# A change to a kernel

A Trainium2 kernel in raw Bass. Each change is traced through the code before it is run; then its result is given, and at the end why.

## The inputs

From the reference program:

~~~python
D_MODEL = 1024
BATCH = 1
SEQ = 256
DEPTH = 1
CHUNK = 64
N_META = 16
Q_BLOCK = 128
EPS = 1e-6
GLA_HEADS = 4
GLA_DK = 64
GLA_DV = 128
GLA_GATE_RANK = 16
GLA_TAU = 16.0
GLA_QK = GLA_HEADS * GLA_DK
GLA_VW = GLA_HEADS * GLA_DV
MLA_HEADS = 4
MLA_Q_RANK = 256
MLA_KV_RANK = 128
MLA_NOPE = 128
MLA_ROPE = 64
MLA_V = 128
MLA_OUT = MLA_HEADS * MLA_V
ROPE_BASE = 10000.0
D_MIX = GLA_VW + MLA_OUT
IN_WIDTHS = (GLA_QK, GLA_QK, GLA_VW, GLA_VW, GLA_GATE_RANK, MLA_Q_RANK, MLA_KV_RANK, MLA_ROPE)
D_IN = sum(IN_WIDTHS)
N_GROUPS = 8
EXPERTS_PER_GROUP = 8
N_EXPERTS = N_GROUPS * EXPERTS_PER_GROUP
TOP_K = 2
D_EXPERT = 512
MOE_BLOCK = 128
DEPTH_2 = 2
N_MEM = 256
N_MIXERS = 2
D_MIX_2 = D_MODEL
XA_HEADS = 4
XA_HEAD_DIM = D_MODEL // 16
D_XA = XA_HEADS * XA_HEAD_DIM
D_TOK = D_MIX_2 - D_XA
CONV_WIDTH = 3
ML_HEADS = 4
ML_HEAD_DIM = D_TOK // ML_HEADS
ML_CHUNK = 64
QK_CONV_WIDTH = 4
D_FF = 256 * int(math.ceil(8 * D_MODEL / 3 / 256))
LN_EPS = 1e-5
def setup_inputs(seed=0):
    out = dict(first_inputs(seed))
    for name, value in second_inputs(seed + 1).items():
        if name != "x":
            out[name + "_2"] = value
    return out
def setup_inputs(seed=0):
    import zlib
    import numpy as np
    out = dict(_drawn_inputs(seed))
    spreads = {}
    factors = {'gla_out_norm': 17.936,
     'mla_q_norm': 5.203,
     'mla_kv_norm': 6.314,
     'router_group_b': 33.719,
     'router_expert_b': 21.985,
     'head_norm_g_2': 29.938,
     'gla_b_a': 3.688,
     'ffn_norm': 7.242}
    for name, (base, spread) in spreads.items():
        noise = np.random.default_rng([zlib.crc32(name.encode()), seed]).standard_normal(out[name].shape)
        drawn = base * np.exp(spread * noise) if base else spread * noise
        out[name] = __import__('jax').numpy.asarray(drawn.astype(out[name].dtype))
    for name, factor in factors.items():
        out[name] = (out[name] * factor).astype(out[name].dtype)
    return out
~~~

## The kernel

This version passes the check below. Parts that the changes do not touch are left out, as marked.

~~~python
import numpy as np
from contextlib import ExitStack
import concourse.bass as bass
from concourse import mybir
F32 = mybir.dt.float32
I32 = mybir.dt.int32
ALU = mybir.AluOpType
ACT = mybir.ActivationFunctionType
AX = mybir.AxisListType
P = 128
D = 1024
KD = D // P
S = 256
TT = S // P
META = 16
# ... lines 16 to 21 left out
GH, DK, DV = 4, 64, 128
# ... lines 23 to 28 left out
NG, EG, NE, DE = 8, 8, 64, 512
SLOT = 32
FAR = 65536.0
QUAD = P // SLOT
# ... lines 33 to 36 left out
OVER_QUADS = -(-OVER_BLOCKS // QUAD)
OVER_AT = QUADS // 2
SLOTS = 8
XCHUNKS = 3 * NE
XH, XD = 4, 64
NM = 256
# ... lines 43 to 51 left out
        self.sem, self.n = sem, 0
# ... lines 53 to 65 left out
def mid(ap, n):
    return ap.unsqueeze(2).broadcast_to([ap.shape[0], ap.shape[1], n])
def rep(ap, n):
    return ap.unsqueeze(1).broadcast_to([ap.shape[0], n, ap.shape[1]])
# ... lines 70 to 73 left out
def expert_chunk(K, c):
    q, j = divmod(c, 3 * QUAD)
    if c >= XCHUNKS - QUAD:
        return K.dram["expert_w_down"][0, QUAD * q:QUAD * (q + 1)].rearrange("e (p k) n -> p e k n", p=P)[:, :, 2 * (j % 2):2 * (j % 2) + 2, 512 * (j % QUAD // 2):512 * (j % QUAD // 2 + 1)]
    return K.dram[("expert_w_gate", "expert_w_up", "expert_w_down")[j // QUAD]][0, QUAD * q + j % QUAD].rearrange("(p k) n -> p (k n)", p=P)
# ... lines 79 to 103 stand in the diff
            sem("f_a_" + n) for n in ("norm", "proj", "gla", "mla", "mem", "route"))
        self.v_u, self.v_ut, self.v_gla, self.v_mla, self.v_route = (sem("f_v_" + n) for n in ("u", "ut", "gla", "mla", "route"))
    def sync(self, sp):
        K, M, Y, ld, dram = self.K, self.M, self.Y, self.ld, self.dram
        w_in = dram["w_in"][0].rearrange("(k p) n -> p k n", p=P)
        wqb = dram["mla_w_qb"][0].rearrange("(k p) (h n) -> k p h n", p=P, h=MH)
        def params(dst, src):
            sp.dma_start(dst, src).then_inc(ld["params"], 16)
        for t in range(TT):
            sp.dma_start(K.h[:, t, :], dram["x"][0, t * P:(t + 1) * P, :]).then_inc(ld[f"x{t}"], 16)
        sp.dma_start(M.Wa[:, :, 0:ROPE], w_in[:, :, C_KR:C_KR + ROPE]).then_inc(ld["a"], 16)
        sp.dma_start(M.Wa[:, :, ROPE:ROPE + RANK], w_in[:, :, C_A:C_A + RANK]).then_inc(ld["a"], 16)
        sp.dma_start(M.Wlat[:, :, :], w_in[:, :, C_QL:C_QL + QR + KVR]).then_inc(ld["lat"], 16)
        sp.dma_start(M.Wk[:, :, :], w_in[:, :, C_K:C_K + GH * DK]).then_inc(ld["k"], 16)
        sp.dma_start(M.Wq[:, :, :], w_in[:, :, C_Q:C_Q + GH * DK]).then_inc(ld["q"], 16)
        sp.dma_start(M.Wv[:, :, :], w_in[:, :, C_V:C_V + GH * DV]).then_inc(ld["v"], 16)
# ... lines 120 to 124 left out
        for half in range(2):
            lo = half * ROPE
            for dst, src in ((slice(META, L), slice(0, S)), (slice(0, META), slice(S, L))):
                params(M.cos[lo:lo + ROPE, dst], dram["rope_cos"][:, src])
# ... lines 129 to 136 stand in the diff
        sp.wait_ge(self.turned, 4)
        sp.dma_start(Y.mem[:, :, :], dram["mem_2"][0].rearrange("(t p) d -> p t d", p=P)).then_inc(ld["mem"], 16)
        sp.dma_start(K.wout[:, :, :], dram["w_out"][0].rearrange("(k p) n -> p k n", p=P)).then_inc(ld["out"], 16)
        sp.wait_ge(self.proj, PROJ["r"])
# ... lines 141 to 161 stand in the diff
        us = M.uT[:, :, META:L]
        def group(o, lhs, rhs):
            for k in range(KD):
                i = pe.matmul(o, lhs(k), rhs(k), start=(k == 0), stop=(k == KD - 1))
            return i
        pe.wait_ge(self.made, 1)
# ... lines 168 to 181 left out
        pe.wait_ge(ld["a"], 32)
        pe.wait_ge(self.v_ut, 5)
        group(ps[0:ROPE + RANK, 5, 0:L], lambda k: M.Wa[:, k, :], lambda k: uS[:, k, :]).then_inc(self.proj, 1)
        pe.wait_ge(ld["lat"], 16)
        group(ps[:, 6, 0:L], lambda k: M.Wlat[:, k, QR:QR + KVR], lambda k: uS[:, k, :]).then_inc(self.proj, 1)
# ... lines 187 to 281 left out
        def scores(qt, bank, n):
            for hh in range(MH):
# ... lines 284 to 288 left out
                if hh % 2:
                    i.then_inc(self.mla, 1)
        pe.wait_ge(self.a_mem, 4)
        pe.wait_ge(self.made, 4)
        scores(0, lambda hh: (6 + hh // 2, (hh % 2) * S), META + P)
        pe.wait_ge(self.a_gla, A_GLA["att"])
        pe.wait_ge(self.a_gla, A_GLA["r"])
# ... lines 296 to 306 stand in the diff
        for t in range(TT):
            for hh in range(GH):
# ... lines 309 to 315 left out
        for qt in range(TT):
# ... lines 317 to 322 left out
            i.then_inc(self.mla, 1)
# ... lines 324 to 339 left out
        i.then_inc(self.mla, 1)
        pe.wait_ge(ld["out"], 16)
        pe.wait_ge(self.v_gla, V_GLA["y"])
# ... lines 343 to 387 stand in the diff
        elif q == 3:
            for k in range(KD):
                i = pe.matmul(ps[:, 7, 0:NM], Y.wk00[:, k, :], Y.memT[:, k, :], start=(k == 0), stop=(k == KD - 1))
# ... lines 391 to 395 left out
        i.then_inc(self.mem, 1)
    def blocks(self, pe):
        K, M, ps = self.K, self.M, self.ps
        pe.wait_ge(self.v_route, V_ROUTE["cmp"])
        pe.matmul(ps[0:1, 7, 0:OVER_QUADS * QUAD], K.ones[0:NE, 0:1], M.cmp[:, :], start=True, stop=True).then_inc(self.route, 1)
    def scalar(self, a):
        K, M, Y, ps, ld, dram = self.K, self.M, self.Y, self.ps, self.ld, self.dram
        def copy(dst, src, sem, **kw):
            a.activation(dst, src, ACT.Copy, **kw).then_inc(sem, 1)
        two = lambda b, n: ps[:, b:b + 2, 0:n]
        a.dma_start(M.hM[:, :], dram["meta_tokens"]).then_inc(ld["meta"], 16)
        a.dma_start(M.mixg[:, :], dram["mix_norm"][0].rearrange("(k p) -> p k", p=P), allow_slow_non_contiguous=True).then_inc(ld["meta"], 16)
        a.wait_ge(self.shown, 1)
# ... lines 409 to 411 left out
        for t in range(TT):
            a.wait_ge(ld[f"x{t}"], 16)
# ... lines 414 to 418 left out
        small = ((M.wa2[:, :], dram["gla_w_a2"][0]), (M.ba[:, :], dram["gla_b_a"][0].rearrange("(n p) -> p n", p=P)),
# ... lines 420 to 422 left out
        for dst, src in small:
# ... lines 424 to 465 left out
        for half in range(2):
# ... lines 467 to 491 left out
        a.wait_ge(self.mla, MLA["pt0"])
        a.wait_ge(self.made, 5)
        copy(M.pTa[:, :, 0:P], ps[:, 6, :].rearrange("p (h t) -> p h t", h=MH), self.a_mla)
        copy(M.pTm[0:META, :, 0:P], ps[0:META, 7, :].rearrange("p (h t) -> p h t", h=MH), self.a_mla)
        a.wait_ge(self.mla, MLA["pt1"])
# ... lines 497 to 503 left out
        for n in range(2):
            a.activation(M.rinv[:, 2 * n:2 * n + 2, :], M.rinv[:, 2 * n:2 * n + 2, :], ACT.Exp, scale=-0.5).then_inc(self.a_gla, 1)
# ... lines 506 to 512 stand in the diff
        for t in range(TT):
# ... lines 514 to 526 stand in the diff
        if q == 3:
            i = a.activation(K.memk[:, 0, 0, :], ps[:, 7, 0:NM], ACT.Copy)
        elif q == 1:
# ... lines 530 to 533 left out
    def vector(self, v):
        K, M, ps, ld = self.K, self.M, self.ps, self.ld
        c = lambda i: K.vc(v, i)
        G8 = lambda ap, n: ap.unsqueeze(2).broadcast_to([P, TT, n])
        natural = lambda t, b: ps[:, 2 * t + b, :].rearrange("p (k n) -> p k n", k=4)
# ... lines 539 to 542 left out
        v.memset(K.eps[:, 0:1], EPS).then_inc(self.shown, 1)
        for t in range(TT):
            v.wait_ge(self.a_norm, t + 1)
            c(v.reciprocal(M.rs[:, t:t + 1], M.rs[:, t:t + 1]))
            v.tensor_scalar(K.u[:, t, :], K.h[:, t, :], M.rs[:, t:t + 1], None, ALU.mult).then_inc(self.v_u, 1)
        v.wait_ge(self.a_norm, 3)
        c(v.reciprocal(M.rsM[:, :], M.rsM[:, :]))
        v.tensor_scalar(M.uM[:, :], M.hM[:, :], M.rsM[:, :], None, ALU.mult).then_inc(self.v_u, 1)
# ... lines 551 to 619 left out
        def highest(n, src):
            v.wait_ge(self.mla, MLA["s0"] + n)
# ... lines 622 to 637 left out
        v.wait_ge(self.masked, 3)
# ... lines 639 to 642 left out
        for n in range(2):
            v.wait_ge(self.a_gla, A_GLA["rinv"] + n)
# ... lines 645 to 669 stand in the diff
        def first_hot(out, val, top):
            c(v.tensor_tensor(M.tmp8[:, :, :], val, G8(top, EG), ALU.is_ge))
# ... lines 672 to 679 left out
        c(v.tensor_reduce(M.m1[:, :], M.sel[:, :, :], AX.X, ALU.max))
        first_hot(M.h1[:, :, :], M.sel[:, :, :], M.m1[:, :])
        c(v.scalar_tensor_tensor(out=M.sel[:, :, :], in0=M.h1[:, :, :], scalar=-BIG, in1=M.sel[:, :, :], op0=ALU.mult, op1=ALU.add))
# ... lines 683 to 693 stand in the diff
        c(v.tensor_tensor(M.t0[:, :], M.t0[:, :], M.gp[:, :], ALU.mult))
        c(v.reciprocal(K.gate[:, 0, :], M.t0[:, :]))
        c(v.tensor_tensor(K.gate[:, 1, :], K.gate[:, 0, :], M.ee[:, :], ALU.mult))
# ... lines 697 to 704 stand in the diff
                          ALU.subtract))
    def marked(self, v, pos, slot):
        K, M = self.K, self.M
        at = [M.gtm[:, 0:2 * TT * NE // (RANKS - 1) + 1, :].rearrange("p e r -> p (e r)")[:, n * TT * NE:(n + 1) * TT * NE]
# ... lines 709 to 713 left out
            i = v.tensor_reduce(slot[:, n, :], at[n], AX.X, ALU.add)
        K.vc(v, i)
# ... lines 716 to 721 stand in the diff
        c(v.tensor_tensor(M.nb[:, :], M.ends[:, :], M.nb[:, :], ALU.subtract))
        v.tensor_copy(K.table[:, OVER_QUADS * QUAD:OVER_QUADS * QUAD + 1], M.ends[0:1, NE - 1:NE])
        c(v.scalar_tensor_tensor(out=M.nb[:, :], in0=M.nb[:, :], scalar=float(SLOT), in1=M.off[:, :], op0=ALU.mult, op1=ALU.add))
        c(v.scalar_tensor_tensor(out=M.e64[:, :, :], in0=M.hot[:, :, :], scalar=1.0 / FAR, in1=rep(M.nb[:, :], TT), op0=ALU.mult, op1=ALU.mult))
        c(v.tensor_tensor(M.pos[:, :, :], M.pos[:, :, :], M.e64[:, :, :], ALU.add))
        self.marked(v, M.pos, K.slot)
        c(v.tensor_scalar(K.slot[:, :, :], K.slot[:, :, :], float(-NE * SLOT), None, ALU.add))
        c(v.tensor_tensor(M.e64[0:NE, 0, :], M.ends[0:NE, :], K.ident[0:NE, 0:NE], ALU.mult))
        c(v.tensor_reduce(M.ecol[:, :], M.e64[0:NE, 0, :], AX.X, ALU.add))
        v.tensor_scalar(M.cmp[:, :], K.iota[0:NE, 0:OVER_QUADS * QUAD], M.ecol[:, 0:1], None, ALU.is_ge).then_inc(self.v_route, 1)
    def table(self, v):
        K, M, ps = self.K, self.M, self.ps
        v.wait_ge(self.route, ROUTE["be"])
        v.tensor_scalar(K.table[:, 0:OVER_QUADS * QUAD], ps[0:1, 7, 0:OVER_QUADS * QUAD], float(NE - 1), None, ALU.min).then_inc(self.v_route, 1)
    def gpsimd(self, g):
        K, M = self.K, self.M
        K.pc(g, g.memset(K.ident[:, :], 0.0))
        g.affine_select(out=K.ident[:, :], in_=K.ident[:, :], compare_op=ALU.not_equal, fill=1.0, base=0, pattern=[[-1, P]],
                        channel_multiplier=1).then_inc(self.made, 1)
        g.wait_ge(self.made, 1)
# ... lines 742 to 754 left out
        K.pc(g, g.affine_select(out=K.earlier[:, :], in_=K.ones[:, :], compare_op=ALU.is_gt, fill=0.0, base=0, pattern=[[1, P]],
                                channel_multiplier=-1))
# ... lines 757 to 790 left out
class Experts:
    def __init__(self, K, E, N, X, front):
        sem = K.sem
        self.front = front
        self.K, self.E, self.N, self.X, self.nc, self.ps = K, E, N, X, K.nc, K.ps
        self.spent = sem("e_spent")
# ... lines 797 to 802 left out
        self.half = [sem(f"e_half{n}") for n in range(QUAD)]
# ... lines 804 to 813 left out
    def sync(self, sp):
        K, E = self.K, self.E
        src = [K.dram["expert_w_" + kind][0].rearrange("e (p k) n -> e p (k n)", p=P) for kind in ("gate", "up", "down")]
        for c in range(SLOTS, XCHUNKS):
# ... lines 818 to 831 left out
            dst = E.W[:, c % SLOTS, :]
            if c < 2 * SLOTS:
                if c % QUAD == 0:
                    for x in range(2):
                        sp.wait_ge(self.early, 2 * QUAD * (c // QUAD - 2) + QUAD * (x + 1))
                        for n in range(c, c + QUAD):
                            sp.dma_start(E.W[:, n % SLOTS, x * D:(x + 1) * D], expert_chunk(K, n)[:, x * D:(x + 1) * D])\
                              .then_inc(E.arrived[n % SLOTS], 16)
                sp.wait_ge(self.spent, c - SLOTS + 1)
                sp.dma_start(dst[:, 2 * D:4 * D], expert_chunk(K, c)[:, 2 * D:4 * D]).then_inc(E.arrived[c % SLOTS], 16)
                continue
            if c < XCHUNKS - QUAD:
                if c % QUAD == 0:
                    sp.wait_ge(self.spent, c - SLOTS + QUAD)
                    sp.dma_start(E.W[:, c % SLOTS:c % SLOTS + QUAD, :], expert_four(K, c)).then_inc(E.arrived[c % SLOTS], 16)
            else:
                sp.wait_ge(self.spent, c - SLOTS + 1)
                dst = dst.rearrange("p (e k n) -> p e k n", e=QUAD, k=2)
                for k in range(2):
                    sp.dma_start(dst[:, :, k, :], expert_chunk(K, c)[:, :, k, :]).then_inc(self.half[c % QUAD] if k else E.arrived[c % SLOTS], 16)
    def tensor(self, pe):
        K, E, N, ps = self.K, self.E, self.N, self.ps
        def gather(sem=None):
# ... lines 855 to 860 left out
            return i
        def turn_mix():
# ... lines 863 to 869 stand in the diff
                for j in range(QUAD):
                    i = pe.matmul(ps[SLOT * j:SLOT * (j + 1), b, :], E.xT[:, x, k, SLOT * j:SLOT * (j + 1)],
# ... lines 872 to 877 stand in the diff
                for c in range(2):
                    for j in range(QUAD):
                        i = pe.matmul(ps[SLOT * j:SLOT * (j + 1), 2 + c, :], E.hT[:, f, SLOT * j:SLOT * (j + 1)],
                                      E.W[:, slot0 + j, f * D + c * 512:f * D + (c + 1) * 512], start=(f == 0), stop=(f == 3))
            return i
        def out_of_slice(c, m, f2):
            w = E.W[:, c % SLOTS, :].rearrange("p (e k n) -> p e k n", e=QUAD, k=2)
            for k in range(2):
                if k == 0:
                    pe.wait_ge(E.arrived[c % SLOTS], 16 * (c // SLOTS + 3) if c % QUAD == 0 else 80)
                else:
                    pe.wait_ge(self.half[c % QUAD], 16)
# ... lines 890 to 892 left out
            i.then_inc(self.spent, 1)
# ... lines 894 to 905 left out
        def pick(q):
            if q == 0:
                pe.wait_ge(self.front.a_route, 4)
            pe.wait_ge(self.select, q + 1)
            if q >= 2:
                pe.wait_ge(self.summed, TT * (q - 1))
# ... lines 912 to 917 stand in the diff
            pe.wait_ge(E.arrived[c % SLOTS], 16 * (c // SLOTS + 1 + 2 * (c >= SLOTS)))
        def wait_four(c):
            for n in range(QUAD if c < 2 * SLOTS else 1):
                wait_chunk(c + n)
        pick(0)
# ... lines 923 to 931 stand in the diff
                self.front.late_memory(pe, q)
            if q == 0:
                self.front.blocks(pe)
            if q == 4:
                pe.wait_ge(self.ld_ln, 80)
                pe.wait_ge(self.front.v_route, V_ROUTE["table"])
                pe.transpose(ps[:, 7, 0:104], N.lnr[:, :], K.ident[0:104, 0:104])
                pe.transpose(ps[:, 7, 104:170], N.cqr[:, :], K.ident[0:66, 0:66]).then_inc(self.ln_mm, 1)
            wait_four(at + QUAD)
            into(1, (at + QUAD) % SLOTS, q % 2, first=(q == 0)).then_inc(self.spent, QUAD)
# ... lines 942 to 944 left out
            if q < QUADS - 1:
                wait_four(at + 2 * QUAD)
                out_of((at + 2 * QUAD) % SLOTS).then_inc(self.spent, QUAD)
            else:
                pe.wait_ge(self.mix_out, QUADS)
# ... lines 950 to 986 left out
    def scalar(self, a):
        K, E, N, ps, dram = self.K, self.E, self.N, self.ps, self.K.dram
        def mix_copy(x):
            return a.activation(E.mixT[:, x, :, :], ps[:, 6, 0:TT * P].rearrange("p (t n) -> p t n", t=TT), ACT.Copy)
        def mix_out(q):
# ... lines 992 to 1035 left out
        K, E, N, ps = self.K, self.E, self.N, self.ps
# ... lines 1037 to 1049 left out
        K, E, N, ps = self.K, self.E, self.N, self.ps
# ... lines 1051 to 1133 left out
RING = 8
FPOS = 3 * NFC
AT_CONV = FPOS
AT_FFN = [0, FPOS + 14, 2 * FPOS + 14, 3 * FPOS + 31]
# ... lines 1138 to 1152 left out
def whole(K, M, E, N, X, Y, out):
    nc, ps, sem, dram, h = K.nc, K.ps, K.sem, K.dram, K.h
# ... lines 1155 to 1157 left out
    arrived = [sem(f"s_arrived{n}") for n in range(RING)]
# ... lines 1159 to 1162 left out
    front = Front(K, M, E, Y)
    moe = Experts(K, E, N, X, front)
    W = X.ring
# ... lines 1166 to 1174 left out
    E, QE = CW - 1, QW - 1
# ... lines 1176 to 1188 left out
    with nc.Block() as block:
# ... lines 1190 to 1227 left out
        def _(pe):
# ... lines 1229 to 1244 left out
            def ffn(n, j):
                at, t0, t1 = AT_FFN[n], slice(0, P), slice(P, S)
# ... lines 1247 to 1328 left out
            def group(i, bank):
                wait_chunk(pe, i)
                for f2 in range(2):
                    for k in range(KD):
                        mm = pe.matmul(ps[:, bank, f2 * S:(f2 + 1) * S], w8(i)[:, k, f2 * P:(f2 + 1) * P], N.xT[:, k, :],
                                       start=(k == 0), stop=(k == KD - 1))
                mm.then_inc(s["spent"], 1)
# ... lines 1336 to 1400 left out
                tile_group(at, 0, 1).then_inc(s["spent"], 1)
                tile_group(at + 1, 1, 1).then_inc(s["spent"], 1)
# ... lines 1403 to 1423 left out
            def lstm():
# ... lines 1425 to 1438 left out
                tile_group(at, 1, 1).then_inc(s["spent"], 1)
                tile_group(at + 1, 2, 1).then_inc(s["spent"], 1)
# ... lines 1441 to 1482 left out
                for st in range(TT):
                    for hh in range(HH):
                        A = PART[hh][0]
# ... lines 1486 to 1528 left out
        def _(a):
# ... lines 1530 to 1541 left out
            def spread(j, t):
                a.wait_ge(s["turned"], 4 * j + 2 * t + 2)
                for k in range(4):
                    src = ps[:, turned_at(j, t) + 1, k * P:(k + 1) * P]
                    dst = N.xT[:, 4 + k, t * P:(t + 1) * P]
                    if j:
                        i = a.activation(dst, src, ACT.Identity, scale=gT(j, 4 + k), bias=bT(j, 4 + k))
                    else:
                        i = a.activation(dst, src, ACT.Copy, scale=gT(j, 4 + k))
                i.then_inc(s["xt_a"], 1)
# ... lines 1552 to 1637 left out
        def _(v):
# ... lines 1639 to 1655 left out
            def spread(j, t):
                v.wait_ge(s["turned"], 4 * j + 2 * t + 1)
                for k in range(4):
                    src = ps[:, turned_at(j, t), k * P:(k + 1) * P]
                    dst = N.xT[:, k, t * P:(t + 1) * P]
                    if j:
                        i = v.tensor_scalar(dst, src, gT(j, k), bT(j, k), ALU.mult, ALU.add)
                    else:
                        i = v.tensor_scalar(dst, src, gT(j, k), None, ALU.mult)
                i.then_inc(s["xt_v"], 1)
# ... lines 1666 to 1683 left out
            def merged(n, j, scale, last):
                add = lambda t, m, x: K.vc.mark(v.scalar_tensor_tensor(out=h[:, t, m * 512:(m + 1) * 512], in0=x, scalar=scale,
# ... lines 1686 to 1747 left out
            def weight_sums(n, x):
# ... lines 1749 to 1757 left out
                if x < 2 * NFC:
                    o, w = o.rearrange("p j (k f) -> p j k f", k=4), w8(i)
                    a11, a12, a21, a22 = w[:, 0:4, 0:P], w[:, 4:8, 0:P], w[:, 0:4, P:FC], w[:, 4:8, P:FC]
                    first = K.vc.mark(v.tensor_tensor(o[:, 0], a21, a22, ALU.add))
# ... lines 1762 to 1765 left out
                else:
                    w = w2(i)
                    b11, b12, b21, b22 = w[:, 0, 0:512], w[:, 0, 512:D], w[:, 1, 0:512], w[:, 1, 512:D]
                    first = K.vc.mark(v.tensor_tensor(o[:, 0], b12, b11, ALU.subtract))
# ... lines 1770 to 1773 left out
            def token_sums(n, j):
# ... lines 1775 to 1777 left out
                first = K.vc.mark(v.tensor_tensor(N.xs[:, 0], b12, b11, ALU.subtract))
# ... lines 1779 to 1782 left out
            def ffn(n, j):
                at = AT_FFN[n]
                def post(cc):
# ... lines 1786 to 1796 left out
                    one = N.p1[:, cc % 2, :, :]
# ... lines 1798 to 1810 left out
                def hidden_sums(cc):
# ... lines 1812 to 1815 left out
                    first = K.vc.mark(v.tensor_tensor(o[:, 0], x[:, 1], x[:, 3], ALU.add))
# ... lines 1817 to 2015 left out
def place(nc, into, prefix, at, end, **shapes):
    for name, (shape, dt) in shapes.items():
        into.tiles[name] = nc.alloc_sbuf_tensor_at(prefix + name, list(shape), dt, offset=at)
        at += -(-int(np.prod(shape[1:])) * 4 // 32) * 32
        assert at <= end, (name, at - end)
    return at
def f(*shape):
    return (shape, F32)
def network(nc, dram, out):
    K = Kit()
    K.nc, K.dram = nc, dram
    with ExitStack() as ctx:
        K.sem = lambda name: ctx.enter_context(nc.semaphore(name))
        K.vc, K.ac, K.pc = Chain(K.sem("v_chain")), Chain(K.sem("a_chain")), Chain(K.sem("p_chain"))
        K.ps = ctx.enter_context(nc.psum_tensor("banks", [P, 8, 512], F32))
# ... lines 2031 to 2037 left out
        at = place(nc, K, "c_", c1, end, memv=f(P, 2, TT, XH * XD))
        N, E, M, X, Y = Kit(), Kit(), Kit(), Kit(), Kit()
        at = place(nc, N, "n_", at, end, lnT=f(P, 170), stats=f(P, TT, 2, 6), mv=f(P, TT, 2), root=f(P, TT), ss=f(P, 2, TT), warm=f(P, 1))
        at = place(nc, K, "k_", at, end, gate=f(P, 2, TT), slot=f(P, 2, TT), slotq=f(P, QUADS, 2 * TT),
                   table=((1, OVER_QUADS * QUAD + 1), I32))
        work = place(nc, E, "e_", at, end, fng=f(P, KD))
        A = end - SLOTS * 16384
        T = [A + n * 16384 for n in range(SLOTS)]
        place(nc, E, "e_", A, end, W=f(P, SLOTS, 4 * D))
        place(nc, X, "x_", A, T[4], ring=f(P, RING, KD * FC))
        low = place(nc, K, "k_", work, A, u=f(P, TT, D))
        E.arrived = [K.sem(f"e_arrived{n}") for n in range(SLOTS)]
        M.fng = E.fng
# ... lines 2051 to 2055 left out
        place(nc, M, "p_", T[6], end, hM=f(META, D), uM=f(META, D), uT=f(P, KD, L), qT=f(P, 2, S), kT=f(P, 2, L), gx=f(P, 2, L), ge=f(P, 2, L),
              gl=f(P, 2, L), gb=f(P, 2, L), keep=f(P, 2, L))
        place(nc, M, "q_", T[0], T[1], kn=f(P, MH, L), qn=f(P, MH, S), vv=f(P, TT, MH * MV))
# ... lines 2059 to 2065 stand in the diff
        place(nc, M, "p_", c1, c1 + 4096, sqkv=f(P, L), krS=f(ROPE, L), rt=f(ROPE, L))
        w0 = place(nc, M, "w_", low, A, v=f(P, TT, GH * DV), qz=f(P, 2, 2, S))
        w1 = place(nc, M, "w_", w0, A, wqn=f(P, 2, MH, NOPE))
        w2 = place(nc, M, "w_", w1, A, vM=f(P, GH * DV), kem=f(P, 2, 4, 2 * META))
        w3 = place(nc, M, "w_", w2, A, wqr=f(P, 2, MH, ROPE), wqs=f(P, 2, MH, ROPE), wkvb=f(P, 1024), cos=f(P, L), sin=f(P, L), qlT=f(P, 2, S),
                   kvT=f(P, L))
        k0 = low + 35 * 1024 + 512
        place(nc, M, "w_", k0 - 2624, k0, wr=f(P, KD, NG + NE), br=f(P, NG + NE))
# ... lines 2074 to 2082 stand in the diff
        place(nc, M, "p_", k0, w4, rk=f(P, L), rq=f(P, S))
        place(nc, M, "q_", k0, w4, junk2=f(P, D))
        place(nc, M, "p_", w5, A, rtq=f(P, 2, S), rtc=f(P, 2, S))
        place(nc, M, "q_", w2, w3, qr=f(ROPE + 1, MH, S))
        n0 = place(nc, E, "e_", low, A, one=f(P, 4, TT, P), pick=f(P, TT, P), mix=f(P, TT, P), mixT=f(P, 2, TT, P))
        n1 = place(nc, E, "e_", n0, A, act=f(P, DE), hid=f(P, DE), xT=f(P, 2, KD, P), hT=f(P, 4, P))
        place(nc, E, "e_", n0, n1, y=f(P, D))
        late = w5 - 12288
        place(nc, M, "r_", n0, n0 + 2048, lg=f(P, TT, NG + NE), t0=f(P, TT), t1=f(P, TT), ge8=f(P, TT, NG), tmp8=f(P, TT, EG), gh=f(P, TT, NG),
              gp=f(P, TT), sel=f(P, TT, EG), m1=f(P, TT), m2=f(P, TT), h1=f(P, TT, EG), h2=f(P, TT, EG), ee=f(P, TT))
        place(nc, M, "r_", n0 + 2048, n0 + 4096, cnt=f(P, NE), nb=f(P, NE), ends=f(P, NE), first=f(P, 2, TT))
        place(nc, M, "r_", n0 + 8192, late - 8192, e64=f(P, TT, NE), x1=f(P, TT, NE), x2=f(P, TT, NE), hot=f(P, TT, NE),
              gtm=f(P, NE, RANKS - 1), i8=f(P, TT, EG), i8i=((P, TT, EG), I32), i32=f(P, RANKS), i32i=((P, RANKS), I32), e32i=((P, NE), I32),
              ecol=f(NE, 1), cmp=f(NE, OVER_QUADS * QUAD), pos=f(P, TT, NE), e32=f(P, NE), off=f(P, NE))
        place(nc, N, "n_", w5 - 12288, w5, lnr=f(104, P), cqr=f(66, P))
        place(nc, N, "n_", A - 4096, A, g=f(P, D))
        n1 = place(nc, X, "x_", low, A, b=f(P, D))
        place(nc, X, "x_", work, low, xT=f(P, KD, S))
# ... lines 2101 to 2120 left out
def rotary_tables():
    pos = np.concatenate([META + np.arange(S), np.arange(META)]).astype(np.float32)
# ... lines 2123 to 2126 left out
def kernel(**inputs):
# ... lines 2128 to 2132 left out
    dram = {name: nc.dram_tensor("in_" + name, a.shape, mybir.dt.from_np(a.dtype), kind="ExternalInput").ap()
# ... lines 2134 to 2138 left out
~~~

## The check

Each version is built for the chip and then run in the instruction-level simulator with its race detector on. The run must end, and the outputs must be finite and agree with the reference within bounds. A version can fail by a data race, a semaphore race, a deadlock, NaN or inf, wrong values, a read of memory that it has not written, or a refusal by the build. The simulator fills memory that was never written with NaN and refuses most reads of bytes that still belong to an earlier tile.

## Change 1, to the kernel above

~~~diff
--- before.py
+++ after.py
@@ -79,25 +79,25 @@
 def counts(*names):
     return {name: n + 1 for n, name in enumerate(names)}
 SCALE = float(NOPE + ROPE) ** -0.5
-N_PARAMS = 22
+N_PARAMS = 23
 WARM = 12
 PROJ = counts("a", "kv", "ql", "gate", "k0", "okv", "oql", "k1", "q", "v0", "v1", "vm", "r0", "r")
 GLA = counts("ket", "att0", "att", "u0", "u1", "u2", "u3", "o", "on0", "on1")
 MLA = counts("kn0", "kn1", "rope", "qn", "vv", "vvm", "s0", "s1", "s2", "s3", "pt0", "pt1", "o")
-ROUTE = counts("h0", "t0", "h1", "t1", "logits", "rank", "be")
+ROUTE = counts("half", "h0", "h1a", "t0", "h1", "t1a", "l0", "t1", "logits", "rank", "total", "be")
 A_PROJ = counts("al", "kr", "sqkv", "sqql", "k0", "k1", "q", "v0", "v1", "vm")
 A_GLA = counts("ln", "eb", "enb", "dec", "ket0", "ket1", "kem", "att0", "att", "r0", "r", "sq0", "sq", "rinv", "rinv1")
 A_MLA = counts("rk", "rq", "kn0", "kn1", "qn", "vv", "vvm", "p0", "p1", "p2", "p3", "p4", "p5", "p6", "p7", "pta0", "pt0", "pta1", "ptb",
                "pt", "y")
 V_GLA = counts("x", "na", "b", "ke", "st0", "st1", "st2", "st3", "or0", "or1", "y0", "y")
 V_MLA = counts("ql", "qr", "m0", "m1", "m2", "m3", "p0", "p1")
-V_ROUTE = counts("h0", "ut0", "h1", "ut1", "rs", "gexp", "dexp", "hot", "cmp", "table")
+V_ROUTE = counts("h0", "h1a", "ut0", "h1", "ut1a", "ut1", "rs", "gexp", "dexp", "hot", "cmp", "table")
 class Front:
     def __init__(self, K, M, E, Y):
         self.K, self.M, self.E, self.Y, self.nc, self.ps, self.dram = K, M, E, Y, K.nc, K.ps, K.dram
         sem = K.sem
         self.ld = {n: sem("f_ld_" + n) for n in ("x0", "x1", "meta", "small", "params", "a", "lat", "k", "q", "v", "r", "out", "mem", "kv")}
-        self.made, self.shown, self.masked = sem("f_made"), sem("f_shown"), sem("f_masked")
+        self.made, self.shown, self.masked, self.mem_out = sem("f_made"), sem("f_shown"), sem("f_masked"), sem("f_mem_out")
         self.turned, self.proj, self.gla, self.mla, self.mem, self.route = (
             sem("f_" + n) for n in ("turned", "proj", "gla", "mla", "mem", "route"))
         self.a_norm, self.a_proj, self.a_gla, self.a_mla, self.a_mem, self.a_route = (
@@ -129,8 +129,9 @@
                 params(M.sin[lo:lo + HR, dst], dram["rope_sin"][HR:ROPE, src])
                 params(M.sin[lo + HR:lo + ROPE, dst], dram["rope_sin"][0:HR, src])
         sp.dma_start(M.Wr[:, :, :], w_in[:, :, C_R:C_R + GH * DV]).then_inc(ld["r"], 16)
-        params(M.wr[:, :, 0:NG], dram["router_group_w"][0].rearrange("(p k) n -> p k n", k=KD))
-        params(M.wr[:, :, NG:NG + NE], dram["router_expert_w"][0].rearrange("(p k) n -> p k n", k=KD))
+        params(M.wr[:, :, 0:NG], dram["router_group_w"][0].rearrange("(k p) n -> p k n", p=P))
+        params(M.wr[:, :, NG:NG + NE], dram["router_expert_w"][0].rearrange("(k p) n -> p k n", p=P))
+        sp.dma_start(M.fngk[:, :], dram["ffn_norm"][0].rearrange("(k p) -> p k", p=P), allow_slow_non_contiguous=True).then_inc(ld["params"], 16)
         params(M.br[:, 0:NG], dram["router_group_b"][0].partition_broadcast(P))
         params(M.br[:, NG:NG + NE], dram["router_expert_b"][0].partition_broadcast(P))
         params(M.fng[:, :], dram["ffn_norm"][0].rearrange("(p k) -> p k", k=KD))
@@ -141,21 +142,24 @@
         sp.wait_ge(self.v_gla, V_GLA["ke"])
         sp.wait_ge(self.a_gla, A_GLA["dec"])
         wkv = [dram["w_kv_mem_2"][l].rearrange("(k p) n -> p k n", p=P) for l in range(2)]
-        sp.dma_start(Y.wkv0[:, :, :], wkv[0][:, :, P:512]).then_inc(ld["kv"], 16)
+        sp.dma_start(Y.wv0[:, :, :], wkv[0][:, :, 256:512]).then_inc(ld["kv"], 16)
+        for c in (6, 0, 1, 2, 3, 4, 5, 7):
+            if c == 0:
+                sp.wait_ge(self.mla, MLA["s3"])
+                sp.dma_start(Y.wk01[:, :, :], wkv[0][:, :, P:256]).then_inc(ld["kv"], 16)
+                sp.wait_ge(self.mla, MLA["o"])
+            if c == 4:
+                sp.wait_ge(self.route, ROUTE["half"])
+            if c == 5:
+                sp.wait_ge(self.route, ROUTE["h1"])
+            sp.dma_start(self.E.W[:, c, :], expert_chunk(K, c)).then_inc(self.E.arrived[c], 16)
+        sp.wait_ge(self.a_route, 4)
+        sp.wait_ge(self.v_route, V_ROUTE["gexp"])
+        sp.dma_start(Y.wk11[:, :, :], wkv[1][:, :, P:256]).then_inc(ld["kv"], 16)
+        sp.dma_start(Y.wv1[:, :, :], wkv[1][:, :, 256:512]).then_inc(ld["kv"], 16)
+        sp.wait_ge(self.mem, 5)
         sp.dma_start(Y.wk00[:, :, :], wkv[0][:, :, 0:P]).then_inc(ld["kv"], 16)
         sp.dma_start(Y.wk10[:, :, :], wkv[1][:, :, 0:P]).then_inc(ld["kv"], 16)
-        for c in (0, 1, 2, 3, 4, 5, 7, 6):
-            if c == 0:
-                sp.wait_ge(self.mla, MLA["o"])
-            if c == 4:
-                sp.wait_ge(self.route, ROUTE["h1"])
-            if c == 6:
-                sp.wait_ge(self.a_route, 4)
-                sp.wait_ge(self.v_route, V_ROUTE["gexp"])
-                sp.dma_start(Y.wk11[:, :, :], wkv[1][:, :, P:256]).then_inc(ld["kv"], 16)
-                sp.dma_start(Y.wv1[:, :, :], wkv[1][:, :, 256:512]).then_inc(ld["kv"], 16)
-                sp.wait_ge(self.mem, 5)
-            sp.dma_start(self.E.W[:, c, :], expert_chunk(K, c)).then_inc(self.E.arrived[c], 16)
     def tensor(self, pe):
         K, M, Y, ps, ld = self.K, self.M, self.Y, self.ps, self.ld
         uS = M.uT
@@ -296,11 +300,11 @@
         scores(1, lambda hh: ((1, 2, 4, 5)[hh], 0), L)
         def keys(half):
             for k in range(4 * half, 4 * half + 4):
-                i = pe.matmul(ps[:, 0, NM:2 * NM], Y.wkv0[:, k, 0:P], Y.memT[:, k, :], start=(k == 0), stop=(k == KD - 1))
+                i = pe.matmul(ps[:, 0, NM:2 * NM], Y.wk01[:, k, :], Y.memT[:, k, :], start=(k == 0), stop=(k == KD - 1))
             if half:
                 i.then_inc(self.mem, 1)
         def values(x):
-            group(ps[:, 1, x * 256:(x + 1) * 256], lambda k: Y.memT[:, k, x * P:(x + 1) * P], lambda k: Y.wkv0[:, k, P:384])\
+            group(ps[:, 1, x * 256:(x + 1) * 256], lambda k: Y.memT[:, k, x * P:(x + 1) * P], lambda k: Y.wv0[:, k, :])\
                 .then_inc(self.mem, 1)
         pe.wait_ge(self.masked, 2)
         pe.wait_ge(self.v_gla, V_GLA["st3"])
@@ -343,45 +347,57 @@
         for t in range(TT):
             for n in range(2):
                 for k in range(4):
-                    pe.matmul(ps[:, 4 + 2 * t + n, :], M.yT[:, k, t * P:(t + 1) * P], K.wout[:, k, n * 512:(n + 1) * 512],
-                              start=(k == 0), stop=False)
+                    i = pe.matmul(ps[:, 4 + 2 * t + n, :], M.yT[:, k, t * P:(t + 1) * P], K.wout[:, k, n * 512:(n + 1) * 512],
+                                  start=(k == 0), stop=False)
+        i.then_inc(self.route, 1)
         pe.wait_ge(self.a_mla, A_MLA["y"])
-        def turn_rows(t):
-            pe.wait_ge(self.v_route, V_ROUTE["h0"] + 2 * t)
-            for k in range(KD):
-                i = pe.transpose(ps[:, 4 + 2 * t + k // 4, (k % 4) * P:(k % 4 + 1) * P], K.h[:, t, k::KD], K.ident[:, :])
-            i.then_inc(self.route, 1)
-        for t in range(TT):
-            for n in range(2):
-                for k in range(4, KD):
-                    i = pe.matmul(ps[:, 4 + 2 * t + n, :], M.yT[:, k, t * P:(t + 1) * P], K.wout[:, k, n * 512:(n + 1) * 512],
-                                  start=False, stop=(k == KD - 1))
-                if (t, n) == (1, 0):
-                    turn_rows(0)
-            i.then_inc(self.route, 1)
-        def logits(t):
-            pe.wait_ge(self.v_route, V_ROUTE["ut0"] + 2 * t)
-            for k in range(KD):
+        def project(t, n):
+            for k in range(4, KD):
+                i = pe.matmul(ps[:, 4 + 2 * t + n, :], M.yT[:, k, t * P:(t + 1) * P], K.wout[:, k, n * 512:(n + 1) * 512],
+                              start=False, stop=(k == KD - 1))
+            return i
+        def turn_rows(t, n):
+            for j in range(4):
+                i = pe.transpose(ps[:, 4 + 2 * t + n, j * P:(j + 1) * P], K.h[:, t, (4 * n + j) * P:(4 * n + j + 1) * P], K.ident[:, :])
+            return i
+        def logits(t, n):
+            for k in range(4 * n, 4 * n + 4):
                 i = pe.matmul(ps[:, 4 + 2 * t, 0:NG + NE], M.rT[:, k, t * P:(t + 1) * P], M.wr[:, k, :], start=(k == 0), stop=(k == KD - 1))
             return i
-        pe.wait_ge(ld["kv"], 48)
-        logits(0)
-        turn_rows(1)
+        project(0, 0)
+        project(0, 1).then_inc(self.route, 1)
+        project(1, 0).then_inc(self.route, 1)
+        pe.wait_ge(self.v_route, V_ROUTE["h0"])
+        turn_rows(0, 0)
+        turn_rows(0, 1).then_inc(self.route, 1)
+        project(1, 1).then_inc(self.route, 1)
+        pe.wait_ge(self.v_route, V_ROUTE["h1a"])
+        turn_rows(1, 0).then_inc(self.route, 1)
+        pe.wait_ge(self.v_route, V_ROUTE["ut0"])
+        logits(0, 0)
+        logits(0, 1).then_inc(self.route, 1)
+        pe.wait_ge(self.v_route, V_ROUTE["h1"])
+        turn_rows(1, 1).then_inc(self.route, 1)
+        pe.wait_ge(self.v_route, V_ROUTE["ut1a"])
+        logits(1, 0)
+        pe.wait_ge(self.v_route, V_ROUTE["ut1"])
+        logits(1, 1).then_inc(self.route, 1)
+        pe.wait_ge(ld["kv"], 32)
         keys(0)
-        logits(1).then_inc(self.route, 1)
         keys(1)
         values(0)
         pe.wait_ge(self.v_route, V_ROUTE["hot"])
         pe.matmul(ps[:, 5, 0:NE], K.earlier[:, :], M.hot[:, 0, :], start=True, stop=True)
         pe.matmul(ps[:, 5, NE:2 * NE], K.earlier[:, :], M.hot[:, 1, :], start=True, stop=False)
-        pe.matmul(ps[:, 5, NE:2 * NE], K.ones[:, :], M.hot[:, 0, :], start=False, stop=True)
-        pe.matmul(ps[:, 5, 2 * NE:3 * NE], K.ones[:, :], M.hot[:, 0, :], start=True, stop=False)
-        pe.matmul(ps[:, 5, 2 * NE:3 * NE], K.ones[:, :], M.hot[:, 1, :], start=False, stop=True).then_inc(self.route, 1)
+        i = pe.matmul(ps[:, 5, NE:2 * NE], K.ones[:, :], M.hot[:, 0, :], start=False, stop=True)
+        i.then_inc(self.route, 1)
+        pe.matmul(ps[:, 2, 0:NE], K.ones[:, :], M.hot[:, 0, :], start=True, stop=False)
+        pe.matmul(ps[:, 2, 0:NE], K.ones[:, :], M.hot[:, 1, :], start=False, stop=True).then_inc(self.route, 1)
         values(1)
     def late_memory(self, pe, q):
         Y, ps = self.Y, self.ps
         if q == 1:
-            pe.wait_ge(self.ld["kv"], 80)
+            pe.wait_ge(self.ld["kv"], 96)
             for x, w in enumerate((Y.wk10, Y.wk11)):
                 for k in range(KD):
                     i = pe.matmul(ps[:, 7, x * NM:(x + 1) * NM], w[:, k, :], Y.memT[:, k, :], start=(k == 0), stop=(k == KD - 1))
@@ -506,7 +522,7 @@
         a.wait_ge(self.mla, MLA["o"])
         copy(M.yT[:, 4:8, :], ps[:, 1:3, :].rearrange("p b (h t) -> p (b h) t", h=2), self.a_mla)
         for t in range(TT):
-            a.wait_ge(self.v_route, V_ROUTE["h0"] + 2 * t)
+            a.wait_ge(self.v_route, V_ROUTE["h1" if t else "h0"])
             K.ac(a, a.activation(M.junk2[:, :], K.h[:, t, :], ACT.Square, scale=D ** -0.5, accum_out=M.ss[:, t:t + 1]))
             root(M.rs[:, t:t + 1], M.ss[:, t:t + 1], P).then_inc(self.a_route, 1)
         a.wait_ge(self.v_route, V_ROUTE["rs"])
@@ -514,13 +530,13 @@
             a.activation(K.u[:, t, :].rearrange("p (k n) -> p k n", k=KD), K.h[:, t, :].rearrange("p (n k) -> p k n", k=KD), ACT.Copy,
                          scale=M.rs[:, t:t + 1]).then_inc(self.a_route, 1)
         a.wait_ge(self.mem, 3)
-        a.activation(K.memk[:, 0, 1, :], ps[:, 0, NM:2 * NM], ACT.Copy)
+        a.activation(K.memk[:, 0, 1, :], ps[:, 0, NM:2 * NM], ACT.Copy).then_inc(self.mem_out, 1)
         a.wait_ge(self.v_route, V_ROUTE["gexp"])
         a.activation(M.ge8[:, :, :], M.ge8[:, :, :], ACT.Exp).then_inc(self.a_route, 1)
         a.wait_ge(self.v_route, V_ROUTE["dexp"])
         a.activation(M.ee[:, :], M.ee[:, :], ACT.Exp).then_inc(self.a_route, 1)
         a.wait_ge(self.mem, 5)
-        a.activation(K.memv[:, 0, :, :], ps[:, 1, :].rearrange("p (t n) -> p t n", t=TT), ACT.Copy)
+        a.activation(K.memv[:, 0, :, :], ps[:, 1, :].rearrange("p (t n) -> p t n", t=TT), ACT.Copy).then_inc(self.mem_out, 1)
     def late_memory_out(self, a, q):
         K, ps = self.K, self.ps
         a.wait_ge(self.mem, 5 + q)
@@ -645,25 +661,36 @@
             v.wait_ge(self.v_gla, V_GLA["or0"] + n)
             v.tensor_tensor(M.yT[:, 2 * n:2 * n + 2, :], M.yT[:, 2 * n:2 * n + 2, :], M.rinv[:, 2 * n:2 * n + 2, :],
                             ALU.mult).then_inc(self.v_gla, 1)
-        for t in range(TT):
-            v.wait_ge(self.route, ROUTE["h0"] + 2 * t)
-            v.tensor_tensor(K.h[:, t, :], K.h[:, t, :], ps[:, 4 + 2 * t:6 + 2 * t, :].rearrange("p b n -> p (b n)"),
-                            ALU.add).then_inc(self.v_route, 1)
-            v.wait_ge(self.route, ROUTE["t0"] + 2 * t)
-            for b in range(2):
-                i = v.tensor_tensor(M.rT[:, 4 * b:4 * b + 4, t * P:(t + 1) * P],
-                                    ps[:, 4 + 2 * t + b, :].rearrange("p (k n) -> p k n", k=4),
-                                    mid(M.fng[:, 4 * b:4 * b + 4], P), ALU.mult)
-            i.then_inc(self.v_route, 1)
+        def turned_row(t, n):
+            return v.tensor_tensor(M.rT[:, 4 * n:4 * n + 4, t * P:(t + 1) * P], natural(2 + t, n), mid(M.fngk[:, 4 * n:4 * n + 4], P), ALU.mult)
+        def half(t, n):
+            x = K.h[:, t, n * 512:(n + 1) * 512]
+            return v.tensor_tensor(x, x, ps[:, 4 + 2 * t + n, :], ALU.add)
+        def logit(t):
+            return v.scalar_tensor_tensor(out=M.lg[:, t, :], in0=ps[:, 4 + 2 * t, 0:NG + NE], scalar=M.rs[:, t:t + 1], in1=M.br[:, :],
+                                          op0=ALU.mult, op1=ALU.add)
+        v.wait_ge(self.route, ROUTE["h0"])
+        half(0, 0)
+        half(0, 1).then_inc(self.v_route, 1)
+        v.wait_ge(self.route, ROUTE["h1a"])
+        half(1, 0).then_inc(self.v_route, 1)
+        v.wait_ge(self.route, ROUTE["t0"])
+        turned_row(0, 0)
+        turned_row(0, 1).then_inc(self.v_route, 1)
+        v.wait_ge(self.route, ROUTE["h1"])
+        half(1, 1).then_inc(self.v_route, 1)
+        v.wait_ge(self.route, ROUTE["t1a"])
+        turned_row(1, 0).then_inc(self.v_route, 1)
+        v.wait_ge(self.route, ROUTE["t1"])
+        turned_row(1, 1).then_inc(self.v_route, 1)
         v.wait_ge(self.a_route, 2)
         v.reciprocal(M.rs[:, :], M.rs[:, :]).then_inc(self.v_route, 1)
         v.wait_ge(self.v_route, V_ROUTE["rs"])
         v.wait_ge(self.masked, 4)
+        v.wait_ge(self.route, ROUTE["l0"])
+        logit(0)
         v.wait_ge(self.route, ROUTE["logits"])
-        for t in range(TT):
-            i = v.scalar_tensor_tensor(out=M.lg[:, t, :], in0=ps[:, 4 + 2 * t, 0:NG + NE], scalar=M.rs[:, t:t + 1], in1=M.br[:, :],
-                                       op0=ALU.mult, op1=ALU.add)
-        c(i)
+        c(logit(1))
         gl = M.lg[:, :, 0:NG]
         c(v.tensor_reduce(M.t0[:, :], gl, AX.X, ALU.max))
         v.tensor_tensor(M.ge8[:, :, :], gl, G8(M.t0[:, :], NG), ALU.subtract).then_inc(self.v_route, 1)
@@ -683,11 +710,15 @@
         c(v.tensor_reduce(M.m2[:, :], M.sel[:, :, :], AX.X, ALU.max))
         v.tensor_tensor(M.ee[:, :], M.m2[:, :], M.m1[:, :], ALU.subtract).then_inc(self.v_route, 1)
         first_hot(M.h2[:, :, :], M.sel[:, :, :], M.m2[:, :])
+        def spread(dst, one, t):
+            return v.tensor_tensor(dst[:, t, :].rearrange("p (g e) -> p g e", g=NG), mid(M.gh[:, t, :], EG), rep(one[:, t, :], NG), ALU.mult)
+        c(v.tensor_tensor(M.sel[:, :, :], M.h1[:, :, :], M.h2[:, :, :], ALU.add))
+        spread(M.hot, M.sel, 0)
+        spread(M.hot, M.sel, 1).then_inc(self.v_route, 1)
         for t in range(TT):
             for dst, one in ((M.x1, M.h1), (M.x2, M.h2)):
-                i = v.tensor_tensor(dst[:, t, :].rearrange("p (g e) -> p g e", g=NG), mid(M.gh[:, t, :], EG), rep(one[:, t, :], NG), ALU.mult)
+                i = spread(dst, one, t)
         c(i)
-        v.tensor_tensor(M.hot[:, :, :], M.x1[:, :, :], M.x2[:, :, :], ALU.add).then_inc(self.v_route, 1)
         v.wait_ge(self.a_route, 6)
         c(v.tensor_reduce(M.gp[:, :], M.ge8[:, :, :], AX.X, ALU.add))
         c(v.tensor_scalar(M.t0[:, :], M.ee[:, :], 1.0, None, ALU.add))
@@ -697,8 +728,8 @@
         v.wait_ge(self.route, ROUTE["rank"])
         rank = ps[:, 5, 0:2 * NE].rearrange("p (t e) -> p t e", t=TT)
         v.tensor_tensor(M.pos[:, :, :], rank, rep(M.e32[:, :], TT), ALU.add)
-        v.tensor_scalar(M.hot[:, :, :], rank, float(SLOT), FAR, ALU.is_ge, ALU.mult)
-        c(v.tensor_copy(M.cnt[:, :], ps[:, 5, 2 * NE:3 * NE]))
+        i = v.tensor_scalar(M.hot[:, :, :], rank, float(SLOT), FAR, ALU.is_ge, ALU.mult)
+        c(i)
         c(v.tensor_tensor(M.e64[:, :, :], M.pos[:, :, :], M.hot[:, :, :], ALU.add))
         self.marked(v, M.e64, M.first)
         c(v.tensor_tensor(K.slotq[:, :, :], rep(M.first[:, :, :].rearrange("p n t -> p (n t)"), QUADS), mid(K.iotaq[:, :], 2 * TT),
@@ -716,6 +747,8 @@
     def bounds(self, v):
         K, M, ps = self.K, self.M, self.ps
         c = lambda i: K.vc(v, i)
+        v.wait_ge(self.route, ROUTE["total"])
+        c(v.tensor_copy(M.cnt[:, :], ps[:, 2, 0:NE]))
         c(v.tensor_tensor(M.gtm[:, :, :], mid(M.cnt[:, :], RANKS - 1), rep(M.i32[:, 1:RANKS], NE), ALU.is_gt))
         c(v.tensor_reduce(M.nb[:, :], M.gtm[:, :, :], AX.X, ALU.add))
         c(v.tensor_tensor_scan(M.ends[:, :], K.ones[:, 0:NE], M.nb[:, :], 0.0, ALU.mult, ALU.add))
@@ -863,7 +896,7 @@
             for t in range(TT):
                 i = pe.transpose(ps[:, 6, t * P:(t + 1) * P], E.mix[:, t, :], K.ident[:, :])
             return i
-        def into(b, slot0, x, ready=None, first=False):
+        def into(b, slot0, x, ready=None, first=False, within=None):
             for k in range(KD):
                 if ready and k % 4 == 0:
                     pe.wait_ge(self.x_out, ready + k // 4)
@@ -872,6 +905,8 @@
                                   E.W[:, slot0 + j, k * DE:(k + 1) * DE], start=(k == 0), stop=(k == KD - 1))
                 if first and k in (1, KD // 2 - 1):
                     i.then_inc(self.early, QUAD)
+                if within and k == 1:
+                    within()
             return i
         def out_of(slot0):
             for f in range(4):
@@ -912,6 +947,8 @@
             gather(self.x_mm)
             if q:
                 pe.wait_ge(self.mix_out, q)
+                mixing(q)
+        def mixing(q):
             pe.wait_ge(self.mixed, q + 1)
             turn_mix().then_inc(self.mix_mm, 1)
         def wait_chunk(c):
@@ -923,9 +960,9 @@
         for q in range(QUADS):
             at = 3 * QUAD * q
             if q == 0:
-                pe.wait_ge(self.mix_out, 1)
+                pe.wait_ge(self.front.mem_out, 2)
             wait_four(at)
-            into(0, at % SLOTS, q % 2, 2 * q + 1, first=(q == 0)).then_inc(self.spent, QUAD)
+            into(0, at % SLOTS, q % 2, 2 * q + 1, first=(q == 0), within=(lambda: mixing(0)) if q == 0 else None).then_inc(self.spent, QUAD)
             if q < QUADS - 1:
                 pick(q + 1)
             if q in (1, 2, 3):
@@ -2059,7 +2096,6 @@
         place(nc, M, "q_", T[1], T[2], sc=f(P, TT * MH, L), ke_t=f(P, TT, 2, S), kem_t=f(P, S), vvM=f(P, MH * MV))
         place(nc, M, "q_", T[2], T[3], pTa=f(P, MH, S), pTb=f(P, MH, P), pTm=f(P, MH, S), att=f(P, TT, GH, P))
         place(nc, M, "q_", T[7], end, sq=f(P, GH, S), rinv=f(P, GH, S), yT=f(P, KD, S))
-        place(nc, Y, "y_", T[6], T[7], wkv0=f(P, KD, 384))
         place(nc, Y, "y_", work, low, mem=f(P, TT, D))
         place(nc, M, "q_", work, low, st=f(P, NCH, 2, DV))
         place(nc, M, "p_", c0, c1, junk=f(P, D))
@@ -2074,9 +2110,11 @@
         place(nc, M, "p_", w3, k0 - 2624, sqql=f(P, 2, S), alT=f(RANK, L))
         w4 = place(nc, M, "w_", k0, A, ke=f(P, 2, L), krz=f(ROPE + 1, 2, L))
         w5 = place(nc, M, "w_", w4, A, wa2=f(RANK, GH * DK), inv128=f(P, P), inv256=f(P, P),
-                   mixg=f(P, KD), ba=f(P, 2), gg=f(P, GH), qg=f(P, 2), kvg=f(P, 1), ss=f(P, TT), rs=f(P, TT), ssM=f(META, 1), rsM=f(META, 1),
+                   mixg=f(P, KD), fngk=f(P, KD), ba=f(P, 2), gg=f(P, GH), qg=f(P, 2), kvg=f(P, 1), ss=f(P, TT), rs=f(P, TT), ssM=f(META, 1), rsM=f(META, 1),
                    dec=f(P, 2, NCH + 1), mx=f(P, TT * MH), rsum=f(P, TT * MH), warm=f(P, 1))
         place(nc, Y, "y_", w5, A, memT=f(P, KD, NM))
+        place(nc, Y, "y_", w5 - 20480, w5 - 12288, wv0=f(P, KD, 256))
+        place(nc, Y, "y_", low + 12288, low + 16384, wk01=f(P, KD, P))
         place(nc, Y, "y_", w5 - 20480, w5, wk00=f(P, KD, P), wk10=f(P, KD, P), wk11=f(P, KD, P), wv1=f(P, KD, 256))
         place(nc, M, "q_", low, w0, rT=f(P, KD, S))
         place(nc, M, "q_", w0, w1, rg=f(P, GH, S))
~~~

### Trace

1. Hunks in order.
- Counts: `N_PARAMS` 23; `ROUTE` has 12 names, `V_ROUTE` 12.
- `Front.__init__`: new semaphore `mem_out`.
- `sync`: `wr` is loaded as (k p) and `fngk` is new. `wv0`, chunk 6 and `wk01` are issued early, chunk 4 after `half`, and `wk00`/`wk10` last.
- `tensor`: keys read `wk01` and values read `wv0`. Projection, transposes and logits are split over banks 4 to 7. The wait `ld["kv"]` 32 moves behind the logits. `rank` is incremented earlier, and `total` goes to bank 2. `late_memory` waits for 96.
- `scalar`: `h1` wait renamed, `mem_out` increments.
- `vector`: half rows, `spread` for `M.hot`, `cnt` moved into `bounds`.
- `Experts.tensor`: `within`, and `mixing(0)` inside `into`.
- `place`: `wkv0` gone; `fngk`, `wv0`, `wk01` added.

2. Do the route counts match? PE increments: half 1, project(0,1) 2=h0, project(1,0) 3=h1a, turn(0,1) 4=t0, project(1,1) 5=h1, turn(1,0) 6=t1a, logits(0,1) 7=l0, turn(1,1) 8=t1, logits(1,1) 9, rank 10, total 11, `blocks` 12=be. Vector: half(0,1) 1, half(1,0) 2, turned(0,1) 3, half(1,1) 4, turned(1,0) 5, turned(1,1) 6, rs 7, gexp 8, dexp 9, hot 10, cmp 11, table 12. All agree. `params` gains one DMA, 22 to 23.

3. Do the banks collide? turn_rows(0,·) writes 4 and 5 after h0, once both half(0,·) reads are done. turn_rows(1,0) writes 6 after h1a, turn_rows(1,1) writes 7 after `h1`. logits(0) overwrites 4 after ut0; logits(1,0) overwrites 6 after ut1a, while turned_row(1,1) reads 7. logit(0) reads 4 while PE is on 6, 0 or 1. Each is closed by its named wait.

4. Is the layout consistent? `K.h[:, t, (4n+j)*P:...]` puts channel k*128+p at partition p; `wr` and `fngk` are both "(k p)". `natural(2 + t, n)` is bank 4+2t+n. The values are right. Vector's wait on `params` is in left-out lines.

5. Space, in bytes above `low`: w0 8192, w1 12288, w2 15360, w3 28864, k0 36352, w4 40704. With `fngk`, w5 is 43232 (MH 4, `dec` padded to 64). `wv0` is 22752 to 30944, the bytes `wk00`/`wk10` had before, shifted by 32. Those extra 32 touch `alT` at 30912. `alT` feeds the gate projection, before `PROJ["r"]`, and sp waits for that. `wk01`, 12288 to 16384, lies on `vM`, `kem` and the start of `qr`. The sp wait for `MLA["s3"]` covers the score reads of `qr`. For `vM`/`kem`, PE's wait for `st3` right after scores(1) places the state matmuls before it, as far as the printed lines show.

6. Chunk 6 fills T[6] to T[7]: `hM`, `uM` and most of `uT`, whose projection reads end at `PROJ["r"]`. Chunk 4 after `half` suits `wout[:, 0:4]` if `wout` begins at T[4]; that placement is left out. Chunks 5 and 7 wait for `h1`, after the last `yT` and `wout` read. `wk00`/`wk10` overwrite `wv0` after mem 5, the last values group.

7. Can other increments meet PE's wait for kv 32? Sources: wv0, wk01, wk11, wv1, wk00, wk10, total 96, which matches `late_memory`. In the old code the kv wait stood before `logits(0)`, so `gexp` could not precede it. Now `logits(1, 1).then_inc` precedes `pe.wait_ge(ld["kv"], 32)`; vector can reach gexp and sp can issue `wk11` before PE has passed that wait. Nothing makes sp see `wk01` land. The Trainium skill's page on DMA says completion is not FIFO per issuing engine and that two DMAs sharing a semaphore can fill each other's count. So wv0 plus wk11 can reach 32 with wk01 unfinished. This is a possible semaphore race, though wk11 is queued behind chunks 5 and 7 and arrives late in practice.

8. `M.hot`. Vector writes it with two `spread` calls and increments `hot`. PE then reads it in three matmuls into bank 5, with `i.then_inc(self.route, 1)` giving rank=10. After that come `pe.matmul(ps[:, 2, 0:NE], K.ones[:, :], M.hot[:, 0, :], ...)` and the same with `M.hot[:, 1, :]`, giving total=11. What does vector do at 10? `v.wait_ge(self.route, ROUTE["rank"])`, then `M.pos`, then `v.tensor_scalar(M.hot[:, :, :], rank, float(SLOT), FAR, ALU.is_ge, ALU.mult)`. That overwrites both halves of `M.hot`. Its only PE wait is 10; the wait for 11 is in `bounds`, later in vector's stream. Before the change one increment followed all five matmuls. So the two bank-2 matmuls' reads and this write have no order between them. If the write wins, `cnt` is summed from 0/65536 flags.

9. Bank 2 itself: its old reader, the `yT` copy, is behind `A_MLA["y"]`, and the `cnt` read is behind `total`. `out_of` on banks 2 and 3 for q=0 follows `blocks`, which waits for `cmp`, after `cnt`. Closed. The bank `gather` uses is left out.

10. `into(0)` now waits for `mem_out` 2, so the bank 0 and bank 1 copies on ScalarE are finished. `mixing(0)` comes after the x_out 1 wait and before the x_out 2 wait; whether a cycle arises depends on the left-out ScalarE order. The transposes go to bank 6, whose logit read is long past.

11. `M.sel` is rewritten through `c(...)` before `spread`, and `x1`/`x2` keep their `c(i)`. Nothing there.

12. Weighing: counts, banks and layout hold. Two ordering faults remain. The `M.hot` overwrite is unordered on every schedule and lies directly behind the rank wait. The kv count needs a late wk01 to do harm, and wk11's increments come later. The forecast is a data race on `M.hot`, with a semaphore race on kv as the alternative.

Verdict before the run: it fails with a data race (chance of passing: 8 in 100).

### Result

The version failed with a semaphore race.

~~~text
SemaphoreRace: SP (I-302) increments semaphore 189:f_ld_kv from 32 to 48 and is not ordered after PE (I-1314)'s wait for it >= 32, which can be met by SP (I-286) (incremented it to 16), SP (I-289) (incremented it to 32) and also by SP (I-289) (incremented it to 32) and this update: on hardware the wait may pass after either.
~~~

## Trying a fix

Step 7 found this: SP's I-302 is the `wk11` load, 32 to 48, and PE's I-1314 is the `ld["kv"]` wait for 32. SP must see 32 before issuing `wk11`. Step 8's separate `M.hot` overwrite needs vector to wait for `total`, so both are mended.

~~~diff
--- before.py
+++ after.py
@@ -156,4 +156,5 @@
         sp.wait_ge(self.a_route, 4)
         sp.wait_ge(self.v_route, V_ROUTE["gexp"])
+        sp.wait_ge(ld["kv"], 32)
         sp.dma_start(Y.wk11[:, :, :], wkv[1][:, :, P:256]).then_inc(ld["kv"], 16)
         sp.dma_start(Y.wv1[:, :, :], wkv[1][:, :, 256:512]).then_inc(ld["kv"], 16)
@@ -729,4 +730,5 @@
         rank = ps[:, 5, 0:2 * NE].rearrange("p (t e) -> p t e", t=TT)
         v.tensor_tensor(M.pos[:, :, :], rank, rep(M.e32[:, :], TT), ALU.add)
+        v.wait_ge(self.route, ROUTE["total"])
         i = v.tensor_scalar(M.hot[:, :, :], rank, float(SLOT), FAR, ALU.is_ge, ALU.mult)
         c(i)
~~~

At SP's new wait only `wv0` and `wk01` have been issued on `kv`, so 32 means both landed, and `wk11` follows the increments PE counts. `total` comes after both bank-2 reads of `M.hot`, while `M.pos` still starts at `rank`. Neither wait adds a cycle in the printed order, and counts and space are unchanged. The remaining risk is a hidden fault in the moved mixing step or the left-out ScalarE order, so a pass is likely but not sure. Chance of passing: 78 in 100.

The patched version passed the check.

The run confirms that the version passes with both waits in place, but it was not run on a chip. SP's wait for 32 cures the kv fault; it costs the freedom to issue `wk11` before `wk01` has landed. The try's "SP must see 32" is too strict: an SP wait for PE's `mem` at 3, which `keys(1)` increments after PE's kv wait, would also order `wk11` after that wait. That form was not run. Vector's wait for `total` gives up the overlap of the flag write with the two bank-2 matmuls. Flags in a tile of their own would keep it. Neither hunk was tested alone.

## Why change 1 failed

The rule is in the message and in the Trainium skill's DMA page: DMAs in flight on one semaphore can fill each other's count, because up to 16 engines finish independently.

In the kernel before, the wait for 48 stood before `logits(0)`. `gexp` needs the logits, so `wk11` could not be issued before that wait had passed.

On a chip `keys(0)` could read `Y.wk01` before it has landed. The harm is possible but rests on a late `wk01`; not run.

The trace in hindsight. Step 7 reached the cause. Step 12 ranked it wrongly: "The kv count needs a late wk01 to do harm, and wk11's increments come later." That weighed likely timing, as step 7's "arrives late in practice" already did, while the check asks only whether an order exists. The printed counts also point the other way: `wk11` needs `gexp`, vector count 8, while the `M.hot` overwrite needs `hot` at 10 and then `rank`. PE's kv wait also stands before all five matmuls that read `M.hot`.

Step 8's race is sound by the code. No run reported it, since the first message names kv and the patched version mends both at once: there vector waits for `total` before the overwrite. The recounts in steps 2 and 5 hold.

To carry over. When a wait on a DMA semaphore is moved later past work that releases a further DMA on the same semaphore, check that this further increment is still ordered after the wait, or after the increments that the wait counts. Rank such a finding by missing order, not by how late the DMA probably is.
